# A change to a kernel

A Trainium2 kernel in Tile. Each change is traced through the code before it is run; then its result is given, and at the end why.

## The reference

~~~python
import numpy as np
def setup_inputs():
    batch, seq, dim = (32, 512, 2048)
    return {'x': np.random.randn(batch, seq, dim).astype(np.float32)}
def reference(x: np.ndarray) -> np.ndarray:
    half_dim = x.shape[-1] // 2
    x1, x2 = (x[..., :half_dim].copy(), x[..., half_dim:].copy())
    silu_x1 = x1 * (1 / (1 + np.exp(-x1)))
    return (silu_x1 * x2).astype(np.float32)
import numpy as _np_drawn
_drawn = setup_inputs
def setup_inputs():
    _np_drawn.random.seed(145520721)
    return _drawn()
~~~

## The kernel

This version passes the check below.

~~~python
from contextlib import ExitStack
import concourse.bass as bass
import concourse.tile as tile
from concourse import bass_utils, mybir
from concourse._compat import with_exitstack
@with_exitstack
def kernel_body(
    ctx: ExitStack,
    tc: tile.TileContext,
    x: bass.AP,
    out: bass.AP,
):
    nc = tc.nc
    P = nc.NUM_PARTITIONS
    x_flat = x.flatten_outer_dims()
    out_flat = out.flatten_outer_dims()
    num_rows, in_cols = x_flat.shape
    half = in_cols // 2
    dt = x_flat.dtype
    K = 8
    KC_EDGE = 2
    KS = 4
    OPENING = [
        (slice(0, None, 4), slice(0, 2)),
        (slice(2, None, 4), slice(0, 4)),
        (slice(2, None, 4), slice(4, None)),
        (slice(0, None, 4), slice(2, None)),
        (slice(1, None, 2), slice(None)),
    ]
    PLAN = [K] * (num_rows // (P * K))
    in_pool = ctx.enter_context(tc.tile_pool(name="in_pool", bufs=2))
    out_pool = ctx.enter_context(tc.tile_pool(name="out_pool", bufs=2))
    plan = []
    row = 0
    for k in PLAN:
        plan.append((row, k))
        row += P * k
    assert row == num_rows
    n_tiles = len(plan)
    def view(flat, i):
        row0, k = plan[i]
        return flat[row0:row0 + P * k].rearrange("(p k) d -> p k d", k=k)
    ctx.enter_context(tc.manual_schedule())
    loaded = {}
    def load(i):
        xt = in_pool.tile([P, K, in_cols], dt, name="xt")
        nc.sync.dma_start(out=xt[:, :plan[i][1], :], in_=view(x_flat, i))
        loaded[i] = xt
    def silu(ot, xt, c, ce):
        nc.scalar.activation(
            out=ot[:, c:ce, :],
            in_=xt[:, c:ce, :half],
            func=mybir.ActivationFunctionType.Silu,
        )
    def mul(ot, xt, c, ce):
        nc.vector.tensor_mul(
            out=ot[:, c:ce, :],
            in0=ot[:, c:ce, :],
            in1=xt[:, c:ce, half:],
        )
    load(0)
    load(1)
    for i in range(n_tiles):
        xt = loaded.pop(i)
        ov = view(out_flat, i)
        ot = out_pool.tile([P, K, half], dt, name="ot")
        if i < n_tiles - 1:
            kc = KC_EDGE if i == 0 else K
            for c in range(0, K, kc):
                silu(ot, xt, c, c + kc)
                mul(ot, xt, c, c + kc)
            for ps, ks in OPENING if i == 0 else [(slice(None), slice(None))]:
                nc.scalar.dma_start(out=ov[ps, ks], in_=ot[ps, ks])
            if i + 2 < n_tiles:
                load(i + 2)
            continue
        for c in range(0, K, KS):
            silu(ot, xt, c, c + KS)
            mul(ot, xt, c, c + KS)
        for c in range(0, K, KS):
            nc.scalar.dma_start(out=ov[:, c:c + KS], in_=ot[:, c:c + KS])
_INS = ['x']
_OUTS = [((32, 512, 1024), 'float32')]
def kernel(**inputs):
    import numpy as _np
    import concourse.bacc as _bacc
    import concourse.tile as _tile
    from concourse import mybir as _mybir
    from concourse.bass_utils import run_bass_kernel_spmd as _run
    nc = _bacc.Bacc("TRN2", target_bir_lowering=False, num_devices=1)
    arrays, args = {}, []
    for name in _INS:
        a = _np.ascontiguousarray(inputs[name])
        if a.dtype.kind in "iu":
            a = a.astype(_np.int64)
        arrays[f"in_{name}_dram"] = a
        args.append(nc.dram_tensor(f"in_{name}_dram", a.shape, _mybir.dt.from_np(a.dtype), kind="ExternalInput").ap())
    for i, (shape, dtype) in enumerate(_OUTS):
        dt = _mybir.dt.from_np(_np.dtype(dtype))
        args.append(nc.dram_tensor(f"out_{i}_dram", shape, dt, kind="ExternalOutput").ap())
    with _tile.TileContext(nc) as tc:
        kernel_body(tc, *args)
    r = _run(nc, [arrays], core_ids=[0])
    got = tuple(r.results[0][f"out_{i}_dram"] for i in range(len(_OUTS)))
    return got[0]
~~~

## The check

Each version is built for the chip and then run in the instruction-level simulator with its race detector on. The run must end, and the outputs must be finite and agree with the reference within bounds. A version can fail by a data race, a semaphore race, a deadlock, NaN or inf, wrong values, a read of memory that it has not written, or a refusal by the build. The simulator fills memory that was never written with NaN and refuses most reads of bytes that still belong to an earlier tile. Tile gives a tile its slot at its first write; tiles of one tag take their slots in the order in which the code first writes them, while other ready work may be reordered; a deadlock over slots is found when the kernel is built. The race detector takes semaphore waits and drains, with what follows from them, as order. Queue order serves between TensorE's matmuls and transposes, except in the row-tile case below; on another engine it does not order a compute instruction's write after an earlier compute instruction's read, whatever the distance. It also counts as data races, when nothing orders them, two engines on one PSUM bank and 32-partition quadrant, reads included; two matmuls from different row tiles of one tiling mode into one bank and quadrant; and two Pool instructions in which different Q7 cores both read or both write the same 16 partitions, the cores being counted from each operand's start partition. A wait on an engine's compute instruction covers its earlier compute instructions. Most reads of SBUF or PSUM bytes last written under another tensor's name are refused, padding included.

## Change 1, to the kernel above

~~~diff
--- before.py
+++ after.py
@@ -20,6 +20,7 @@
     K = 8
     KC_EDGE = 2
     KS = 4
+    WARM = 512
     OPENING = [
         (slice(0, None, 4), slice(0, 2)),
         (slice(2, None, 4), slice(0, 4)),
@@ -58,6 +59,8 @@
             in0=ot[:, c:ce, :],
             in1=xt[:, c:ce, half:],
         )
+    warm = ctx.enter_context(tc.tile_pool(name="warm_pool", bufs=1)).tile([P, 2, WARM], dt, name="warm")
+    nc.scalar.dma_start(out=warm[:, 1, :], in_=warm[:, 0, :])
     load(0)
     load(1)
     for i in range(n_tiles):
~~~

### Trace

1. The diff has two hunks.
   - Hunk 1 adds the Python constant `WARM = 512`. It touches no memory.
   - Hunk 2 opens a pool `warm_pool` with bufs=1 and takes from it one fp32 SBUF tile `warm` of shape [128, 2, 512]. It then issues `nc.scalar.dma_start(out=warm[:, 1, :], in_=warm[:, 0, :])` ahead of `load(0)`. No PSUM is touched and no existing tag is altered.

2. Space per partition:
   - `in_pool` is 2 slots × 8 × 2048 × 4 = 131072 bytes.
   - `out_pool` is 2 × 8 × 1024 × 4 = 65536 bytes.
   - `warm_pool` is 1 × 2 × 512 × 4 = 4096 bytes.
   
   The sum is 200704 bytes, or 196 KiB. The Trainium skill's SBUF page gives about 208 KiB usable on trn2, so 12 KiB remain and space gives no refusal.

3. Is the DMA legal? Both sides are SBUF and both are fp32, so there is no cast. Both start at partition 0 and cover [128, 512]. The partition comes from dim 0, and the inner run is 512 contiguous elements, or 2048 bytes. The source covers bytes 0..2047 of the row and the destination bytes 2048..4095, so the two sides are disjoint. The scalar queue is a hardware DMA queue and a plain copy is allowed on it. Nothing here is refused as an operand rule.

4. Does the tile get a slot? Its first write is this DMA's `out=warm[:, 1, :]`. The tag `warm` has a single tile and a single slot, so no release has to come first. The same instruction also reads the tile, before any separate instruction has written it. The builder may settle the slot at this instruction, since it carries the write. Whether the builder also rejects a read of a tile with no earlier writer is not visible in the printed lines.

5. Who writes `warm[:, 0, :]` before it is read? The writers in the file are:
   - `load`, which writes `xt`.
   - `silu` and `mul`, which write `ot`.
   - The stores, which write `out`.
   - The new DMA, which writes `warm[:, 1, :]`.
   
   No memset, DMA or engine instruction names half 0. All 128 × 512 source elements are therefore unwritten when the DMA reads them. That half belongs to no earlier tile either, as the pool is new and the instruction is the first in the kernel. The source holds the simulator's NaN fill, and this is a read of memory that the kernel has not written. The copy is unconditional and sits at the head of the scalar queue, so it happens on every run.

6. Could the NaN reach an output? `warm` is never used again. `silu` reads `xt[:, c:ce, :half]`, `mul` reads `ot` and `xt[:, c:ce, half:]`, and the stores read `ot`. The output values stay as before. That does not excuse the read itself, because the check names an unwritten read as a failure whatever becomes of the bytes.

7. Does the new DMA disturb the main loop?
   - At i=0, with kc=2, there are four chunks of silu and mul into `ot` slot 0. The five OPENING stores cover partitions 0,4,… for k 0:2 and 2:8, partitions 2,6,… for k 0:4 and 4:8, and the odd partitions for all k. Each element goes out once.
   - `load(2)` then waits for the release of `xt` slot 0.
   - The plan has 16384 / 1024 = 16 entries. A middle trip such as i=7 uses one chunk and one store, then `load(9)`.
   - At i=15, two chunks are followed by two stores.
   
   None of these touches warm's bytes, since pools opened together in one context hold separate ranges. Nothing later uses the new DMA's data, and no cycle of waits forms.

8. Is there a race on `warm`? There is one reader and one writer, both inside a single DMA on disjoint halves, and no second access exists. Nothing is left unordered, and Tile assigns the semaphore.

9. Weighing: space, shapes, loop order and races all close. The unwritten source `in_=warm[:, 0, :]` does not close, and it is met on the kernel's first data movement on every schedule. A builder complaint about a tile read before any write is the nearest alternative, and a NaN report on the way is another. The copy being let through as harmless is a small possibility. The forecast is a failure by a read of never-written memory.

Verdict before the run: it reads memory that it has not written, or goes out of bounds (chance of passing: 6 in 100).

### Result

The version read memory that it had not written, or went out of bounds.

~~~text
RuntimeError: Attempt to read data for sbuf tensor warm_66 (id: 6) accessed memory that's uninitialized
~~~

## Trying a fix

Step 5 of the trace found this fault: the message's sbuf tensor `warm_66` is the tile `warm`, and the uninitialized memory is `warm[:, 0, :]`, the DMA's source. A repair has to write that half before the DMA, keeping the early transfer on the scalar queue.

~~~diff
--- before.py
+++ after.py
@@ -61,4 +61,5 @@
         )
     warm = ctx.enter_context(tc.tile_pool(name="warm_pool", bufs=1)).tile([P, 2, WARM], dt, name="warm")
+    nc.vector.memset(warm[:, 0, :], 0.0)
     nc.scalar.dma_start(out=warm[:, 1, :], in_=warm[:, 0, :])
     load(0)
~~~

The memset fills all 128 × 512 source elements, and Tile makes the DMA wait for it as a read after a write. The slot is then taken at the memset. Space stays at 196 KiB per partition. The vector engine gains one instruction with no wait ahead of its multiplies, so no cycle forms. The remaining risk is an objection to the never-read destination half, which seems small. Chance of passing: 95 in 100.

The patched version passed the check.

The run confirms that writing the source half is enough for the check; the patched version was not run on a chip. The patch cures the fault and keeps the early DMA on the scalar queue. It gives up the DMA's free start: that queue now waits for a vector instruction first. The source could also be filled by `nc.gpsimd.memset`, which was not tried.

## Why change 1 failed

The deciding rule is the check's own: a DMA may not read SBUF memory before the kernel has written it, whatever becomes of the bytes. Before the change no line read an unwritten tile, since `load` fills `xt` and `silu` fills `ot` before their readers. By the code, stale bytes on a chip would reach no output; a chip was not run.

The trace in hindsight. The real cause was reached, and step 5 decided it. The space sum recounts to 131072 + 65536 + 4096 = 200704 bytes, and the plan to 16 entries, with `load(9)` issued at i=7. Step 4 left open whether the builder would reject a tile read with no earlier writer; the result is an uninitialized read on a named SBUF tensor, not a refused build, which settles that doubt. It also settles the doubts in step 9 about a NaN report and about the copy being let through. The trace named no second fault, and the patched version passed without showing one.

To carry over. When a change adds an instruction that reads a fresh tile, such as a warm-up or dummy DMA, find what writes its whole source range before the read, even if the bytes it reads are never used. A write by the same DMA to another part of the tile does not count.
